# Seven-product scheme for a second up-projection chunk in the last three feed-forward layers, with its raw prefetch and row-form set-up

A Trainium2 kernel in Tile, reviewed for correctness before it was run.

## The reference

~~~python
import jax, jax.numpy as jnp
from jax import lax
import numpy as np
D_MODEL = 1024
BATCH = 1
SEQ = 256
DEPTH = 2
CHUNK = 64
N_MIXERS = 2
N_CONV_LAYERS = (DEPTH + 1) // 2
N_MLA_LAYERS = DEPTH // 2
D_FF = 2816
FFN_RES_WEIGHT = 0.5
CONV_WIDTH = 31
N_HEADS = 8
QK_NOPE = 128
QK_ROPE = 64
V_HEAD = 128
Q_LORA = 512
KV_LORA = 256
ROPE_THETA = 10000.0
Q_BLOCK = 128
RMS_EPS = 1e-6
POS_OFFSET_MAX = 65536
kernel_name = "hybrid_conformer_conv_mla_macaron"
def rmsnorm(x, g):
    xf = x.astype(jnp.float32)
    y = xf * lax.rsqrt(jnp.mean(xf * xf, axis=-1, keepdims=True) + RMS_EPS) * g.astype(jnp.float32)
    return y.astype(x.dtype)
def swiglu_ffn(h, w1, w3, w2):
    return (jax.nn.silu(h @ w1) * (h @ w3)) @ w2
def conv_module(h, w_pw1, w_dw, g_norm, w_pw2):
    u = h @ w_pw1
    a, b = jnp.split(u, 2, axis=-1)
    u = a * jax.nn.sigmoid(b)
    u = lax.conv_general_dilated(
        u, w_dw[:, None, :].astype(u.dtype), window_strides=(1,),
        padding=[(CONV_WIDTH - 1, 0)],
        dimension_numbers=("NWC", "WIO", "NWC"),
        feature_group_count=D_MODEL)
    u = jax.nn.silu(rmsnorm(u, g_norm))
    return u @ w_pw2
def apply_rope(x, cos, sin):
    half = x.shape[-1] // 2
    xf = x.astype(jnp.float32)
    x1, x2 = xf[..., :half], xf[..., half:]
    out = jnp.concatenate([x1 * cos - x2 * sin, x2 * cos + x1 * sin], axis=-1)
    return out.astype(x.dtype)
def mla(h, positions, w_a, g_q, g_kv, w_uq, w_ukv, w_o):
    a = h @ w_a
    c_q = rmsnorm(a[..., :Q_LORA], g_q)
    c_kv = rmsnorm(a[..., Q_LORA:Q_LORA + KV_LORA], g_kv)
    k_rope = a[..., Q_LORA + KV_LORA:]
    q = jnp.einsum("bsc,chd->bshd", c_q, w_uq)
    q_nope, q_rope = q[..., :QK_NOPE], q[..., QK_NOPE:]
    kv = jnp.einsum("bsc,chd->bshd", c_kv, w_ukv)
    k_nope, v = kv[..., :QK_NOPE], kv[..., QK_NOPE:]
    inv_freq = ROPE_THETA ** (-2.0 * jnp.arange(QK_ROPE // 2, dtype=jnp.float32) / QK_ROPE)
    ang = positions.astype(jnp.float32)[..., None] * inv_freq
    cos, sin = jnp.cos(ang), jnp.sin(ang)
    q_rope = apply_rope(q_rope, cos[:, :, None, :], sin[:, :, None, :])
    k_rope = apply_rope(k_rope, cos, sin)
    seq = h.shape[1]
    scale = (QK_NOPE + QK_ROPE) ** -0.5
    chunk_id = jnp.arange(seq) // CHUNK
    outs = []
    for blk in range(seq // Q_BLOCK):
        q0, q1 = blk * Q_BLOCK, (blk + 1) * Q_BLOCK
        s = (jnp.einsum("bqhd,bkhd->bhqk", q_nope[:, q0:q1], k_nope[:, :q1],
                        preferred_element_type=jnp.float32)
             + jnp.einsum("bqhr,bkr->bhqk", q_rope[:, q0:q1], k_rope[:, :q1],
                          preferred_element_type=jnp.float32)) * scale
        mask = chunk_id[q0:q1, None] >= chunk_id[None, :q1]
        s = jnp.where(mask[None, None], s, -jnp.inf)
        p = jax.nn.softmax(s, axis=-1).astype(v.dtype)
        outs.append(jnp.einsum("bhqk,bkhd->bqhd", p, v[:, :q1]))
    o = jnp.concatenate(outs, axis=1)
    return o.reshape(o.shape[0], seq, N_HEADS * V_HEAD) @ w_o
def setup_inputs(seed: int = 0) -> dict:
    key = jax.random.key(seed)
    ks = jax.random.split(key, 24)
    f32 = jnp.float32
    def w(k, shape, fan_in):
        return jax.random.normal(k, shape, f32) * (fan_in ** -0.5)
    def gain(k, shape):
        return 1.0 + 0.02 * jax.random.normal(k, shape, f32)
    x = jax.random.normal(ks[0], (BATCH, SEQ, D_MODEL), f32)
    offset = jax.random.randint(ks[1], (BATCH, 1), 0, POS_OFFSET_MAX, dtype=jnp.int32)
    positions = offset + jnp.arange(SEQ, dtype=jnp.int32)[None, :]
    return {
        "x": x,
        "positions": positions,
        "ffn_norm1": gain(ks[2], (DEPTH, D_MODEL)),
        "ffn1_w1": w(ks[3], (DEPTH, D_MODEL, D_FF), D_MODEL),
        "ffn1_w3": w(ks[4], (DEPTH, D_MODEL, D_FF), D_MODEL),
        "ffn1_w2": w(ks[5], (DEPTH, D_FF, D_MODEL), D_FF),
        "mix_norm": gain(ks[6], (DEPTH, D_MODEL)),
        "ffn_norm2": gain(ks[7], (DEPTH, D_MODEL)),
        "ffn2_w1": w(ks[8], (DEPTH, D_MODEL, D_FF), D_MODEL),
        "ffn2_w3": w(ks[9], (DEPTH, D_MODEL, D_FF), D_MODEL),
        "ffn2_w2": w(ks[10], (DEPTH, D_FF, D_MODEL), D_FF),
        "conv_w_pw1": w(ks[11], (N_CONV_LAYERS, D_MODEL, 2 * D_MODEL), D_MODEL),
        "conv_w_dw": w(ks[12], (N_CONV_LAYERS, CONV_WIDTH, D_MODEL), CONV_WIDTH),
        "conv_norm": gain(ks[13], (N_CONV_LAYERS, D_MODEL)),
        "conv_w_pw2": w(ks[14], (N_CONV_LAYERS, D_MODEL, D_MODEL), D_MODEL),
        "mla_w_a": w(ks[15], (N_MLA_LAYERS, D_MODEL, Q_LORA + KV_LORA + QK_ROPE), D_MODEL),
        "mla_q_norm": gain(ks[16], (N_MLA_LAYERS, Q_LORA)),
        "mla_kv_norm": gain(ks[17], (N_MLA_LAYERS, KV_LORA)),
        "mla_w_uq": w(ks[18], (N_MLA_LAYERS, Q_LORA, N_HEADS, QK_NOPE + QK_ROPE), Q_LORA),
        "mla_w_ukv": w(ks[19], (N_MLA_LAYERS, KV_LORA, N_HEADS, QK_NOPE + V_HEAD), KV_LORA),
        "mla_w_o": w(ks[20], (N_MLA_LAYERS, N_HEADS * V_HEAD, D_MODEL), N_HEADS * V_HEAD),
        "final_norm": gain(ks[21], (D_MODEL,)),
    }
def reference(x, positions, ffn_norm1, ffn1_w1, ffn1_w3, ffn1_w2, mix_norm, ffn_norm2,
              ffn2_w1, ffn2_w3, ffn2_w2, conv_w_pw1, conv_w_dw, conv_norm, conv_w_pw2,
              mla_w_a, mla_q_norm, mla_kv_norm, mla_w_uq, mla_w_ukv, mla_w_o, final_norm):
    h = x
    for i in range(DEPTH):
        h = h + FFN_RES_WEIGHT * swiglu_ffn(rmsnorm(h, ffn_norm1[i]), ffn1_w1[i], ffn1_w3[i], ffn1_w2[i])
        m = rmsnorm(h, mix_norm[i])
        j = i // N_MIXERS
        if i % N_MIXERS == 0:
            h = h + conv_module(m, conv_w_pw1[j], conv_w_dw[j], conv_norm[j], conv_w_pw2[j])
        else:
            h = h + mla(m, positions, mla_w_a[j], mla_q_norm[j], mla_kv_norm[j],
                        mla_w_uq[j], mla_w_ukv[j], mla_w_o[j])
        h = h + FFN_RES_WEIGHT * swiglu_ffn(rmsnorm(h, ffn_norm2[i]), ffn2_w1[i], ffn2_w3[i], ffn2_w2[i])
    return rmsnorm(h, final_norm)
_drawn_inputs = setup_inputs
def setup_inputs(seed=0):
    import zlib
    import numpy as np
    out = dict(_drawn_inputs(seed))
    spreads = {}
    factors = {'ffn_norm1': 4.755,
     'mix_norm': 4.206,
     'ffn_norm2': 5.764,
     'conv_norm': 3.963,
     'mla_q_norm': 8.0,
     'mla_kv_norm': 8.0,
     'final_norm': 2.762}
    for name, (base, spread) in spreads.items():
        noise = np.random.default_rng([zlib.crc32(name.encode()), seed]).standard_normal(out[name].shape)
        drawn = base * np.exp(spread * noise) if base else spread * noise
        out[name] = __import__('jax').numpy.asarray(drawn.astype(out[name].dtype))
    for name, factor in factors.items():
        out[name] = (out[name] * factor).astype(out[name].dtype)
    return out
~~~

## The kernel before

This version passed the check below.

Parts that the change does not touch are left out, as marked.

~~~python
import math
from contextlib import ExitStack
import numpy as np
import concourse.bass as bass
import concourse.tile as tile
from concourse import mybir
from concourse.masks import make_identity
from concourse._compat import with_exitstack
F32 = mybir.dt.float32
F32R = mybir.dt.float32r
BF16 = mybir.dt.bfloat16
I32 = mybir.dt.int32
AF = mybir.ActivationFunctionType
ALU = mybir.AluOpType
AX = mybir.AxisListType
P = 128
D = 1024
S = 256
NT = S // P
KT = D // P
DFF = 2816
NF = DFF // P
HB = 2048
CHUNK = 64
TAPS = 31
PAD = TAPS - 1
KP = TAPS + 1
H = 8
NOPE = 128
ROPE = 64
VH = 128
QL = 512
KVL = 256
THETA = 10000.0
EPS = 1e-6
RAW_BUFS = 4
W_BUFS = 5
WARM = 21
PIECES = 2
BEHIND = 6
SEVEN_UP = {0: (3,), 1: (3,), 2: (3,), 3: (3,)}
SEVEN_DOWN = (0, 1, 2, 3)
CONV_DVE = (0, 2, 4)
CONV_POOL = (1, 3)
CONV_FIRST = (0, 1)
CONV_PAIRS = 6
CONV_LAST = (5, 7)
CONV_HALVES = {(5, 0): 14, (7, 0): 31, (5, 1): 15, (7, 1): 17}
CONV_DIAG = 3
CONV_STEPS = ((0, 0), (1, 0), (0, 1), (1, 1), (2, None), (3, None), (4, None), (5, None), (6, None), (7, 0))
CONV_TILES = (0, 1, 2, 3, 4, 5, 6, 7)
CONV_ORDER = (0, 2, 1, 4, 3, 6, 5, 7)
SCALE = float((NOPE + ROPE) ** -0.5)
GCOL = {}
_n = 0
for _name, _w in (("ffn1_0", 8), ("ffn1_1", 8), ("mix_0", 8), ("mix_1", 8), ("ffn2_0", 8),
                  ("ffn2_1", 8), ("conv", 8), ("q", 4), ("kv", 2)):
    GCOL[_name] = _n
    _n += _w
NG = _n
def _parts(x, n, bits):
    out = []
    for _ in range(n):
        e = math.frexp(x)[1] - bits
        p = math.floor(x * 2.0 ** -e) * 2.0 ** e
        out.append(p)
        x -= p
    return out + [x]
@with_exitstack
def trunk(ctx: ExitStack, tc: tile.TileContext, x, xt, first, pos, invf, gfin, wdw,
          f1w13, f1w2, f2w13, f2w2, cw1, cw2, wa, wuq, wukv, wo, wpair, out):
    nc = tc.nc
    const = ctx.enter_context(tc.tile_pool(name="const", bufs=1))
    rawp = ctx.enter_context(tc.tile_pool(name="raw", bufs=RAW_BUFS))
    wp = ctx.enter_context(tc.tile_pool(name="w", bufs=W_BUFS))
    xp = ctx.enter_context(tc.tile_pool(name="x", bufs=1))
    tmp = ctx.enter_context(tc.tile_pool(name="tmp", bufs=2))
    small = ctx.enter_context(tc.tile_pool(name="small", bufs=4))
    dram = ctx.enter_context(tc.tile_pool(name="dram", bufs=1, space=bass.MemoryType.DRAM))
    ps = ctx.enter_context(tc.tile_pool(name="ps", bufs=1, space=bass.MemoryType.PSUM))
    n_uid = [0]
    def uid(s):
        n_uid[0] += 1
        return f"{s}_{n_uid[0]}"
    BANKS = {"A": 4, "B": 3, "C": 1}
    def bank(tag, name):
        return ps.tile([P, 512], F32, tag=tag, name=uid(name), bufs=BANKS[tag])
# ... lines 88 to 90 left out
    blocks = []
    conv_block = {}
    for i in range(2):
        for w13, w2 in ((f1w13, f1w2), (f2w13, f2w2)):
            n_ffn = 2 * i + (w13 is f2w13)
            for cc_ in range(5):
                if cc_ in SEVEN_UP.get(n_ffn, ()):
                    four = [w13[i, m, 2 * cc_ + a_] for a_ in range(2) for m in range(2)]
                    blocks += seven(four)
                    continue
                for m in range(2):
                    blocks += [w13[i, m, 2 * cc_ + a_] for a_ in range(2)]
            blocks += [w13[i, a_, 10] for a_ in range(2)]
            if n_ffn in SEVEN_DOWN:
                blocks += seven([w2[i, a_] for a_ in range(4)])
            blocks += [w2[i, a_] for a_ in range(4 if n_ffn in SEVEN_DOWN else 0, NF // 2)]
            if w13 is f1w13:
                if i == 0:
                    for m in (-1, -2, -3, -4, *CONV_TILES):
                        blocks += [cw2[-m - 1] if m < 0 else ("whole", cw1[m])]
                        conv_block[m] = len(blocks) - 1
                else:
                    blocks += [wa[0], wa[1], wa[2][:, :1280], wa[3][:, :1280]]
                    blocks += [wuq[2], wuq[0], wukv[0], wukv[1], wuq[1]]
                    blocks += [wo[a_] for a_ in range(H // 2)]
    loaded = []
    n_used = [0]
    ahead_of = {}
    def order(ins, first):
        tc.add_manual_dep(ins.ins, first.name, mybir.DependencyInfo(
            mybir.DependencyClass.NoSync, mybir.DependencyReason.DATA), reason="order")
    def behind(ins):
        for first in ahead_of.get(ins.ins.engine, [])[-BEHIND:]:
            order(ins, first)
    casts = {}
    thirds = {}
    turns = []
    last_read = [None]
    placed = []
    last_turn = [None]
    raws = {}
    def raw_to(last):
        while len(loaded) + len(raws) < last:
            src = blocks[len(loaded) + len(raws)]
            assert not isinstance(src, tuple)
            raw = rawp.tile([P, HB], F32, tag="raw", name=uid("raw"))
            raws[len(loaded) + len(raws)] = raw, nc.sync.dma_start(raw[:, :src.shape[-1]], src)
    def fetched(src, raw=None):
        if raw is None:
            raw = rawp.tile([P, HB], F32, tag="raw", name=uid("raw"))
        dma = nc.sync.dma_start(raw, src)
        if turns:
            order(dma, turns[-1].ins)
        return raw
    def load_seven(j, four, b, pieces):
        hi = wp.tile([P, HB], F32R, tag="hi", name=uid("hi"))
        lo = wp.tile([P, HB], F32R, tag="lo", name=uid("lo"))
        n = len(loaded)
        if j == 0:
            b["d"], b["y"], b["c"], b["x"] = (fetched(four[i]) for i in (2, 1, 0, 0))
            nc.gpsimd.dma_start(b["y"], four[3], accum_op=ALU.add)
            nc.gpsimd.dma_start(b["x"], four[1], accum_op=ALU.add)
        elif j == 3:
            nc.gpsimd.dma_start(b["x"], four[3], accum_op=ALU.add)
        elif j == 5:
            fetched(four[3], b["c"])
        elif j == 6:
            nc.gpsimd.dma_start(b["x"], four[2], accum_op=ALU.add)
        raw = b["xcdxycx"[j]]
        for i in range(pieces):
            c = slice(i * HB // pieces, (i + 1) * HB // pieces)
            casts[n, i] = (nc.scalar.copy(hi[:, c], raw[:, c]),
                           nc.vector.tensor_sub(lo[:, c], raw[:, c], hi[:, c].bitcast(F32)))
            for cast in casts[n, i]:
                behind(cast)
        return hi, lo
    def load(src, pieces=1):
        if isinstance(src, tuple) and src[0] == "seven":
            return load_seven(*src[1:], pieces)
        if isinstance(src, tuple):
            raw = rawp.tile([P, HB], F32, tag="raw", name=uid("raw"))
            nc.sync.dma_start(raw, src[1])
            return raw
        n = src.shape[-1]
        there = len(loaded) in raws
        raw = raws.pop(len(loaded))[0] if there else rawp.tile([P, HB], F32, tag="raw", name=uid("raw"))
        hi = wp.tile([P, HB], F32R, tag="hi", name=uid("hi"))
        lo = wp.tile([P, HB], F32R, tag="lo", name=uid("lo"))
        if there:
            pass
        elif len(loaded) < 7:
            for i in range(pieces if len(loaded) < 4 else 1):
                c = slice(i * n // pieces, (i + 1) * n // pieces) if len(loaded) < 4 else slice(n)
                fetch(raw[:, c], src[:, c])
        else:
            dma = nc.sync.dma_start(raw[:, :n], src)
            if turns:
                order(dma, turns[-1].ins)
        for i in range(pieces):
            c = slice(i * n // pieces, (i + 1) * n // pieces)
            low = nc.gpsimd if len(loaded) == conv_block[-4] else nc.vector
            casts[len(loaded), i] = (nc.scalar.copy(hi[:, c], raw[:, c]),
                                     low.tensor_sub(lo[:, c], raw[:, c], hi[:, c].bitcast(F32)))
            for cast in casts[len(loaded), i] if len(loaded) not in placed else ():
                behind(cast)
        return hi, lo
# ... lines 197 to 207 left out
    def load_ahead(ahead=W_BUFS - 2):
        load_to(min(len(blocks), n_used[0] + ahead))
    def load_to(last):
        while len(loaded) < last:
# ... lines 212 to 222 left out
    G = const.tile([P, NG], F32, name="G")
    h = [const.tile([P, D], F32, name=f"h{tb}") for tb in range(NT)]
    xk = wp.tile([P, HB], F32, tag="hi", name="xk").rearrange("p (k t) -> p k t", t=S)
    x0 = wp.tile([P, HB], F32, tag="lo", name="x0")
    nc.scalar.dma_start(x0[:, :S + NG], first)
    first_raw = [rawp.tile([P, HB], F32, tag="raw", name=uid("raw")) for _ in range(2)]
    first_dma = []
    def fetch(to, src):
        dma = nc.sync.dma_start(to, src)
        if first_dma:
            order(dma, first_dma[-1].ins)
        first_dma.append(dma)
    for k in range(KT):
        c = slice(k % 4 * 512, k % 4 * 512 + 512)
        fetch(first_raw[k // 4][:, c], blocks[k // 4][:, c])
        if k % 2 == 0 or k == 3:
            kx = slice(k, k + 2) if k > 3 else slice(max(k, 1), max(k, 1) + 1)
            fetch(xk[:, kx], xt[:, kx])
    ident = const.tile([P, P], F32, name="ident")
    make_identity(nc, ident)
    neghalf = const.tile([P, 1], F32, name="neghalf")
    nc.gpsimd.memset(neghalf, -0.5)
    eps = const.tile([P, 1], F32, name="eps")
    nc.gpsimd.memset(eps, EPS)
    nc.gpsimd.tensor_copy(G, x0[:, S:S + NG])
    nc.scalar.activation(const.tile([P, 1], F32, name="silu"), neghalf, AF.Silu)
    still = const.tile([P, 256], BF16, name="still")
    nc.vector.memset(still, 0.0)
    def keep_warm(n, tag="C", after=None):
        b = bank(tag, "warm")
        for _ in range(n):
            mm = nc.tensor.matmul(b[:, :256], still[:, :P], still, start=True, stop=True)
            if after is not None:
                order(mm, after.ins)
    keep_warm(WARM)
# ... lines 258 to 263 left out
    def sums_of_rows(x11, x12, x21, x22, first=None):
        sums = [(0, x22, x21, x22, ALU.subtract), (2, x21, x11, x21, ALU.subtract),
                (1, x11, x22, x11, ALU.subtract), (3, x12, x12, x11, ALU.add)]
        for n, out, left, right, op in sums:
            ins = nc.vector.tensor_tensor(out, left, right, op=op)
            if first is not None:
                order(ins, first.ins)
        return sorted(((n, out) for n, out, *_ in sums), key=lambda s: s[0])
    def whole_rows(xh, xl, after=()):
        x = rawp.tile([P, HB], F32, tag="raw", name=uid("xs")).rearrange("p (k t) -> p k t", t=S)
# ... lines 274 to 292 left out
    def seven_products(xh, xl, forms, banks, late={}):
# ... lines 294 to 308 left out
        kept = tmp.tile([P, 512], F32, tag="s", name=uid("p5"))
# ... lines 310 to 318 left out
        order(casts[n0 + 6, 0][1], add.ins)
        for high, low in gates[-2 * NT:-NT] if not late else ():
            order(low, casts[n0 + 2, PIECES - 1][1].ins)
        late_gates = []
        for high, low in gates[-NT:] if not late else ():
            late_gates.append((high, low))
        product(4, forms[2], c21, False)
# ... lines 326 to 339 left out
    def rstd(src, n, name, scale_in=1.0, after=(), both=False):
        ss = small.tile([P, 2], F32, tag="ss", name=uid("ss"))
        for i in range(2):
            squares(ss, src, n, i, scale_in, after if i or both else ())
        return power(ss, n, name)
    def squares(ss, src, n, i, scale_in=1.0, after=()):
        nh = n // 2
        junk = tmp.tile([P, 512], F32, tag="s", name=uid("junk"))
        sq = nc.scalar.activation(junk[:, :nh], src[:, i * nh:(i + 1) * nh], AF.Square, scale=scale_in,
                                  accum_out=ss[:, i:i + 1])
        for a in after:
            order(sq, a.ins)
        return sq
    def power(ss, n, name):
        ms = small.tile([P, 2], F32, tag="ms", name=uid("ms"))
        nc.gpsimd.tensor_tensor(ms[:, 0:1], ss[:, 0:1], ss[:, 1:2], op=ALU.add)
        nc.gpsimd.tensor_scalar(ms[:, 1:2], ms[:, 0:1], 1.0 / n, EPS, op0=ALU.mult, op1=ALU.add)
        r = small.tile([P, 1], F32, tag="r", name=uid(name))
        nc.gpsimd.tensor_tensor(r, ms[:, 1:2], neghalf, op=ALU.pow)
        return r
    def transposed(src, q, n, after=(), turned=None):
        b = bank("B", "tp")
        for j in range(n):
            tp = nc.tensor.transpose(b[:, j * P:(j + 1) * P], src[:, (q + j) * P:(q + j + 1) * P], ident)
            if turned is not None:
                turned.append(tp)
            for a in after:
                order(tp, a.ins)
        return b
    @urgent
    def split_rows(src, q, n, gcol, dh, dl, tb, after=(), low_after=(), turned=None,
                   lows=None):
        b = transposed(src, q, n, after, turned)
        for j in range(n):
            k = q + j
            g = G[:, gcol + k:gcol + k + 1]
            high = nc.scalar.activation(dh[:, k, tbs(tb)], b[:, j * P:(j + 1) * P], AF.Copy, scale=g)
        for j in range(n):
            k = q + j
            g = G[:, gcol + k:gcol + k + 1]
            low = nc.vector.scalar_tensor_tensor(dl[:, k, tbs(tb)], b[:, j * P:(j + 1) * P], g,
                                                 dh[:, k, tbs(tb)].bitcast(F32), op0=ALU.mult, op1=ALU.subtract)
            if lows is not None:
                lows.append(low)
            for a in low_after:
                order(low, a.ins)
        return high
    def turn_blocks(pool, src, n, tag, after=(), b=None):
        w = n * P
        t = pool.tile([P, 512], F32, tag=tag + "t", name=uid(tag + "t"), bufs=2)
        last_turn[0] = nc.vector.transpose(t[:, :w], src.rearrange("p (t j q) -> p j t q", t=n, q=32))
        d = dram.tile([P, w], F32, tag=tag + "d", name=uid(tag + "d"), bufs=4)
        dv = d.rearrange("(j p) (i c) -> i p j c", p=32, c=32 * n)
# ... lines 393 to 396 left out
        if b is None:
            b = pool.tile([P, 512], F32, tag=tag + "b", name=uid(tag + "b"), bufs=3 if tag == "g" else 2)
        last_read[0] = nc.sync.dma_start(b[:, :w], d)
        return b[:, :w].rearrange("p (i t q) -> p t i q", i=4, q=32)
    class Norm:
        def __init__(self, gname, half=False, turn_by_dma=None):
# ... lines 403 to 411 left out
            self.xh = xp.tile([P, KT, S], F32R, tag="Xh", name=uid("Xh"))
            self.xl = xp.tile([P, KT, S], F32R, tag="Xl", name=uid("Xl"))
# ... lines 414 to 423 left out
        def rms(self, tb):
            self.r[tb] = rstd(h[tb], D, "R", after=(self.high,) if self.first_ahead else
                              self.turned and (self.first_high,) if tb == 0 else (), both=tb and self.first_ahead)
            if self.half:
                r = small.tile([P, 1], F32, tag="rh", name=uid("rh"))
                nc.gpsimd.tensor_scalar(r, self.r[tb], 0.5, None, op0=ALU.mult)
                self.rh[tb] = r
        def early(self, i, apart=False):
# ... lines 432 to 443 left out
            elif i == 2:
                self.part(0, 1)
                self.rms(0)
            elif i == 3 and not self.pool:
                self.part(1, 0)
        def first_parts(self, i):
            self.first_cols.append(self.columns(self.first_turns[i], 1 - i, 0))
        @urgent
        def begin(self):
            if not self.both:
                raw_to(len(loaded) + RAW_BUFS - self.by_dram)
            first = [dma for raw, dma in raws.values()]
# ... lines 456 to 508 left out
    def first_rows(X):
        act_last = dve_last = None
        for i in range(2):
            loaded.append((wp.tile([P, HB], F32R, tag="hi", name=uid("hi")),
                           wp.tile([P, HB], F32R, tag="lo", name=uid("lo"))))
        for k in range(KT):
# ... lines 515 to 526 left out
            for ins in on_act:
                if act_last is not None:
                    order(ins, act_last.ins)
                act_last = ins
            for ins in on_dve:
                if dve_last is not None:
                    order(ins, dve_last.ins)
                dve_last = ins
    class Plain:
        def __init__(self, gname, act):
            self.col = GCOL[gname]
            self.x = xp.tile([P, KT, S], F32, tag="Xh", name=uid("Xp"))
            self.ss = [small.tile([P, 2], F32, tag="ss", name=uid("ss")) for _ in range(NT)]
            self.turned = []
            self.hn = xp.tile([P, NT, D], F32, tag="Xl", name=uid("hn"))
        @urgent
        def half(self, tb, i):
            sq = squares(self.ss[tb], h[tb], D, i)
            if tb == 0 and i == 1:
                self.sq = sq
                table = nc.scalar.activation(small.tile([P, 1], F32, tag="silu", name="sigm"), self.ss[0][:, 1:],
# ... lines 548 to 577 left out
    class Final:
        def __init__(self, act):
            self.gf = act.tile([P, D], F32, tag="gf", name="gf")
            order(nc.sync.dma_start(self.gf, gfin.partition_broadcast(P)), turns[-1].ins)
            root = nc.scalar.activation(small.tile([P, 1], F32, tag="silu", name="sqrt"), eps, AF.Sqrt)
# ... lines 583 to 587 left out
        def piece(self, tb, c):
            n = c.stop - c.start
            self.pieces += 1
            t = rows.tile([P, 512], F32, tag="hb" if self.pieces % 2 else "ht", name=uid("hg"), bufs=2)
            q = small.tile([P, 1], F32, tag="fq", name=uid("fq"))
            junk = tmp.tile([P, 512], F32, tag="s", name=uid("junk"))
# ... lines 594 to 597 left out
            if self.n[tb] < D:
                e = small.tile([P, 1], F32, tag="fe", name=uid("fe"))
# ... lines 600 to 602 left out
            r = small.tile([P, 1], F32, tag="r", name=uid("R"))
            m = small.tile([P, 1], F32, tag="ms", name=uid("ms"))
# ... lines 605 to 617 left out
    class Rows:
# ... lines 619 to 639 left out
        def finish(self, rh, make_next, act, apart=False):
# ... lines 641 to 659 left out
            for i, (tb, d) in enumerate(((0, 1), (0, 0), (1, 0), (1, 1)) if apart else
                                        ((0, 0), (0, 1), (1, 0), (1, 1))):
                halves = self.last and i == 3
                for o0, o1 in ((0, 256), (256, 512)) if halves else ((0, 512),):
                    o, f0 = (bank("B", "o")[:, :256], self.nk - 4) if halves else (self.o[tb, d], 0)
                    for a, part in enumerate(parts):
                        after = nxt.turned if i == 3 and a == 1 and rh is not None and not self.last else ()
                        after_last = (done, *(nxt.turned if i == 3 else ())) if rh is None and i and a else ()
                        mm = self.mm(part, nb - nl + a, tb, d, o, f0, self.nk, o0, o1, after, after_last)
# ... lines 669 to 686 left out
    def ffn(X, make_next, beside=lambda: None, apart=False):
        n = n_ffns[0]
        n_ffns[0] += 1
        with tc.tile_pool(name=uid("ffn"), bufs=1) as act:
            return ffn_in(act, X, make_next, beside, apart, SEVEN_UP.get(n, ()), n in SEVEN_DOWN)
    def ffn_in(act, X, make_next, beside, apart, seven_up, seven_down):
        down_sums, first_form = [], {}
        Gh = act.tile([P, NF, S], F32R, tag="Gh", name=uid("Gh"))
        Gl = act.tile([P, NF, S], F32R, tag="Gl", name=uid("Gl"))
        def turn(c, tb, w, g):
            n = w // P
            f = slice(4 * c, 4 * c + n)
            bv = turn_blocks(act, g[:, :w], n, "g", (), rows4[:, 2 * c + tb, :] if seven_down and c < 2 else None)
            gh = Gh[:, f, tbs(tb)].rearrange("p t (i q) -> p t i q", q=32)
            low = Gl[:, f, tbs(tb)].rearrange("p t (i q) -> p t i q", q=32)
            gates.append((nc.scalar.copy(gh, bv), nc.vector.tensor_sub(low, bv, gh.bitcast(F32))))
        def first_chunk(X, u):
            kn = HB // 512
            parts = weights(3, False)
            X.begin()
            parts += weights(1, False)
            X.weigh()
            for m in range(2):
                for tb in range(NT):
                    u[m, tb] = bank("A", "u")
            last = None
            groups = [(0, 0, (4, 5, 6, 7, 0, 1, 2, 3) if X.by_dram else range(8)), (1, 0, range(4)), (0, 1, range(8)), (1, 0, range(4, 8)), (1, 1, range(8))]
            if X.first_ahead:
                groups[1:4] = [(1, 0, range(8)), (0, 1, range(8))]
            for n, (m, tb, ks) in enumerate(groups):
                if n == 2:
                    X.late()
                elif n == 3:
                    load_ahead()
                for k in ks:
                    hi, lo = parts[2 * m + k // kn]
                    c = slice(k % kn * 512, k % kn * 512 + 512)
                    begins, ends = (k == ks[0], k == ks[-1]) if len(ks) == KT else (k == 0, k == KT - 1)
                    mm = mm3(u[m, tb], X.xh[:, k, tbs(tb)], X.xl[:, k, tbs(tb)], hi[:, c], lo[:, c], begins,
                             ends, (last,) if last is not None and k in (ks[0], 0) else ())
                    if k == 7 and ks[-1] == 3:
                        last = mm
                last = mm
        def down():
            z11, z21, z12, z22 = (rows4[:, n, :] for n in range(4))
            down_sums.extend(sums_of_rows(z11, z12, z21, z22, casts[n_used[0], 0][1] if X.whole else None))
            first_form.update(forms_of(down_sums[:1], *(act.tile([P, 2, S], F32R, tag=tag, name=uid(tag))
                                                        for tag in ("s1h", "s1l"))))
        for c in range(6):
            both = c == 5
            w = 256 if both else 512
            kn = HB // 512
            u = {}
            if c == 0 and X.pool:
                first_chunk(X, u)
            if seven_up and c == min(seven_up) - 2:
                after = [casts[5, PIECES - 1][1]] if X.whole else ()
                forms = forms_of(sums_of_rows(*whole_rows(X.xh, X.xl, after)), Gh[:, 14:], Gl[:, 14:])
            if both and seven_down:
                down()
            if c in seven_up:
                for key in ((0, 0), (0, 1), (1, 1), (1, 0)):
                    u[key] = bank("A", "u")
                seven_products(X.xh, X.xl, forms, {(tb, m): b for (m, tb), b in u.items()})
                beside()
                beside()
            for m in range(0 if u else 1 if both else 2):
                parts = weights(KT // kn, c > 0 or m > 0)
                before = None
                if X.whole and c == 0 and m == 0:
                    load_to(4)
                for tb in range(NT):
                    u[m, tb] = bank("A", "u")
                steps = [(k, tb) for k in range(KT) for tb in range(NT)]
                if not (X.whole and c == 0 and m == 0):
                    steps.sort(key=lambda t: (t[0] // kn, t[1]))
                if not X.whole and c == 0 and m == 0:
                    steps.sort(key=lambda t: t[1])
                if X.whole and c == 0 and m == 0:
                    steps = [(k, tb, kind) for k in range(KT) for kind in "hlx" for tb in range(NT)]
                elif X.whole and c == 0:
                    steps = [*((k, tb, kind) for i in (0, 2) for kind in ("hx", "l") for tb in range(NT)
                               for k in (i, i + 1)), *((k, tb, "lhx") for k, tb in steps[2 * kn:])]
                for i, (k, tb, *kinds) in enumerate(steps):
                    hi, lo = parts[k // kn]
                    j = k % kn
                    after = X.between if X.between and c == 0 and m == 0 and i == 2 else ()
                    args = (X.xh[:, k, tbs(tb)], X.xl[:, k, tbs(tb)], hi[:, j * 512:(j + 1) * 512],
                            lo[:, j * 512:(j + 1) * 512])
                    if not X.whole and c == 0 and m == 0 and i == KT:
                        after = (first_mm,)
                    if kinds and m == 0:
                        some(u[m, tb], kinds[0], *args, (k, kinds) == (0, ["h"]), (k, kinds) == (KT - 1, ["x"]))
                    elif kinds:
                        mm = some(u[m, tb], kinds[0], *args, (k, kinds[0]) == (0, "hx"), k == KT - 1)
                        if before is not None:
                            order(mm, before.ins)
                        before = mm if k < kn else None
                    else:
                        first_mm = mm3(u[m, tb], *args, k == 0, k == KT - 1, after)
# ... lines 787 to 798 left out
            for tb in range(NT):
                s = tmp.tile([P, 512], F32, tag="s", name=uid("s"))
                nc.scalar.activation(s[:, :w], u[0, tb][:, :w], AF.Silu, scale=X.r[tb])
                mul = urgent(nc.vector.tensor_mul) if c in seven_up or c + 1 in seven_up else nc.vector.tensor_mul
                mul(s[:, :w], s[:, :w], u[0, tb][:, w:] if both else u[1, tb])
                turn(c, tb, w, s)
        o = Rows(Gh, Gl, NF, make_next is Final, seven_down)
        if seven_down:
            both = (xp.tile([P, KT, S], F32R, tag=tag, name=uid("rows")) for tag in ("Xh", "Xl"))
# ... lines 808 to 818 left out
    def conv(X, make_next):
        with tc.tile_pool(name="conv", bufs=1) as act:
            return conv_in(act, X, make_next)
    def conv_in(act, X, make_next):
        ones = const.tile([P, P], F32, name="ones")
        nc.gpsimd.memset(ones, 1.0)
        V = act.tile([P, KT, PAD + S], F32, tag="V", name="V")
        nc.gpsimd.memset(V[:, :, :PAD], 0.0)
        VP = V[:, CONV_PAIRS, :].rearrange("p (g t) -> p g t", g=2)
        nc.gpsimd.memset(VP[:, 1, :PAD // 2], 0.0)
        Zh = act.tile([P, KT, S], F32R, tag="Zh", name="Zh")
        Zl = act.tile([P, KT, S], F32R, tag="Zl", name="Zl")
        diag = act.tile([P, CONV_DIAG, P], F32, tag="diag", name="diag")
# ... lines 832 to 836 left out
        def products(i, part, t, u, after=None):
            w = loaded[conv_block[i]]
            last_products.clear()
            for k in range(KT):
                c = slice(k * 2 * P + part * P, k * 2 * P + (part + 1) * P)
                mm = nc.tensor.matmul(u[:, t], w[:, c], X.x[:, k, t], start=(k == 0), stop=(k == KT - 1))
                if after is not None:
                    order(mm, after.ins)
                last_products.append(mm)
            return mm
        @urgent
        def sigmoid(gate, t):
            sg = tmp.tile([P, 512], F32, tag="s", name=uid("sg"))
# ... lines 850 to 864 left out
        for n, (i, tb) in enumerate(CONV_STEPS):
            t = every if tb is None else tbs(tb)
            load_to(conv_block[CONV_TILES[min(CONV_TILES.index(i) + 2, KT - 1)]] + 1)
            gate, u = bank("A", "gate"), bank("A", "u")
            mm = products(i, 1, t, gate, mm)
# ... lines 870 to 874 left out
        Y = xp.tile([P, KT, S], F32, tag="Xl", name="Y")
# ... lines 876 to 890 left out
        behind(nc.scalar.activation(small.tile([P, 1], F32, tag="silu", name="silu2"), neghalf, AF.Silu))
# ... lines 892 to 903 left out
        def taps_dve(k, j0, j1, t, there=None):
# ... lines 905 to 907 left out
            for j in range(j0, j1):
                v, w = V[:, k, j + t.start:j + t.stop], dw[:, k, j:j + 1]
                y = acc[(j - j0) % 2][:, c]
                if j == j0 + 1 and there is not None:
                    dve_first.append(nc.vector.scalar_tensor_tensor(y, v, w, there, op0=ALU.mult, op1=ALU.add))
                elif j - j0 < 2:
# ... lines 914 to 919 left out
        def taps_pool(k, j0, j1, t):
            if j1 - j0 < TAPS and k not in part:
                part[k] = act.tile([P, S], F32, name=uid("part"))
            if k not in odd:
                odd[k] = act.tile([P, S], F32, tag="odd", name=uid("odd"), bufs=2)
            y = [(part[k] if j1 - j0 < TAPS else Y[:, k, :])[:, t], odd[k][:, t]]
            for j in range(j0, j1):
# ... lines 927 to 930 left out
                else:
                    p = act.tile([P, S], F32, tag="prod", name=uid("prod"), bufs=6)
# ... lines 933 to 938 left out
        def square(k, t):
            if k not in sq:
                sq[k] = act.tile([P, S], F32, tag="sq", name=uid("sq"), bufs=8)
            return nc.scalar.activation(sq[k][:, t], Y[:, k, t], AF.Square)
        def total(k, tb):
            i = CONV_ORDER.index(k)
            if tb not in msb:
                msb[tb] = bank("B", "ms")
            return nc.tensor.matmul(msb[tb][:, :1], sq[k][:, tbs(tb)], ones[:, :1], start=(i == 0),
# ... lines 948 to 953 left out
        def normed(tb, after=()):
            ms = small.tile([P, 1], F32, tag="msc", name=uid("msc"))
            ms_ins = nc.scalar.activation(ms, msb[tb][:, :1], AF.Identity, scale=1.0 / D, bias=eps)
            rc = small.tile([P, 1], F32, tag="rc", name=uid("rc"))
# ... lines 958 to 963 left out
            for k in (range(0, 1), range(1, 2), range(2, 4), range(4, 6), range(6, 8)):
                z = act.tile([P, 2, 2, P], F32, tag="z", name=uid("z"), bufs=3)
# ... lines 966 to 982 left out
        for k in CONV_ORDER:
            if k not in CONV_LAST:
                square(k, every)
        def halves(tb, after=None):
# ... lines 987 to 1017 left out
        first_pool, first_prods = pool_last[-1], prods_last[-1]
        early = [k for k in CONV_ORDER if k not in CONV_LAST]
        mm = sums_of(0, early[:-1], mm)
        u_last = products(7, 0, tbs(1), last_u, mm)
# ... lines 1022 to 1082 left out
        nxt = None
        n_used[0] = max(conv_block.values()) + 1
        load_ahead()
        raw_to(len(loaded) + 1)
# ... lines 1087 to 1141 left out
    def rope_tables(first):
        pi = const.tile([P, NT], I32, name="pi")
        fetch(pi, pos)
        fr = const.tile([P, 32], F32, name="fr")
        fetch(fr, invf)
        pf = const.tile([P, NT], F32, name="pf")
        order(nc.vector.tensor_copy(pf, pi), first.ins)
        ang = const.tile([P, NT, 32], F32, name="ang")
# ... lines 1150 to 1154 left out
        k = const.tile(shape, F32, name="turns")
        nc.vector.tensor_scalar(k, a, 1.0 / (2 * math.pi), magic, op0=ALU.mult, op1=ALU.add)
        nc.vector.tensor_scalar(k, k, -magic, None, op0=ALU.add)
        kh = const.tile(shape, F32, name="turns_h")
        nc.vector.tensor_scalar(kh, k, 1.0 / 2048, magic, op0=ALU.mult, op1=ALU.add)
        nc.vector.tensor_scalar(kh, kh, -magic, 2048.0, op0=ALU.add, op1=ALU.mult)
        kl = const.tile(shape, F32, name="turns_l")
        nc.vector.tensor_sub(kl, k, kh)
        r = const.tile(shape, F32, name="red")
# ... lines 1164 to 1167 left out
        lim = 3.1415925
        nc.vector.tensor_scalar(r, r, -lim, lim, op0=ALU.max, op1=ALU.min)
        ra = const.tile(shape, F32, name="red_abs")
        nc.vector.tensor_scalar(ra, r, -1.0, None, op0=ALU.mult)
        nc.vector.tensor_max(ra, ra, r)
        nc.vector.tensor_scalar(ra, ra, -1.0, math.pi / 2, op0=ALU.mult, op1=ALU.add)
        cc = const.tile([P, NT, 2, 32], F32, name="cc")
        sn = const.tile([P, NT, 2, 32], F32, name="sn")
# ... lines 1176 to 1181 left out
    def rope(pool, dst, src, n, cc, sn, tb, after=()):
        w = n * 64
        t1, t2 = (pool.tile([P, w], F32, tag=f"rp{w}", name=uid("rp"), bufs=6 if n > 1 else 4) for _ in range(2))
        a = t1[:, :w].rearrange("p (n i f) -> p n i f", i=2, f=32)
        b = t2[:, :w].rearrange("p (n i f) -> p n i f", i=2, f=32)
        full = [P, n, 2, 32]
        turned = [nc.vector.tensor_tensor(a, src, cc[:, tb, :, :].unsqueeze(1).to_broadcast(full), op=ALU.mult)]
        for i in range(2):
            turned.append(nc.vector.tensor_tensor(b[:, :, i, :], src[:, :, 1 - i, :],
                                                  sn[:, tb, i, :].unsqueeze(1).to_broadcast([P, n, 32]), op=ALU.mult))
        for ins in turned:
# ... lines 1193 to 1195 left out
    def mla(X, make_next, cc, sn):
        with tc.tile_pool(name="mla", bufs=1) as act:
            return mla_in(act, X, make_next, cc, sn)
    def mla_in(act, X, make_next, cc, sn):
        R = X.r
        CQ = act.tile([P, H, S], F32R, tag="CQ", name="CQ")
        CQh, CQl = CQ[:, :4, :], CQ[:, 4:, :]
        CKh = act.tile([P, 2, S], F32R, tag="CKh", name="CKh")
        CKl = act.tile([P, 2, S], F32R, tag="CKl", name="CKl")
        KA = act.tile([P, S], F32R, tag="KA", name="KA")
        QA = {}
        KR = act.tile([P, 2, S], F32R, tag="KR", name="KR")
        QR = act.tile([P, 2, H // 2, S], F32R, tag="QR", name="QR")
# ... lines 1209 to 1216 left out
        def low(parts, w, tb, last):
            u = bank("A", "a")
            for n, a in enumerate((1, 0) if last is None else (0, 1)):
                hi, lo = parts[a]
                for j in range(4):
                    k = 4 * a + j
                    last_low[0] = mm3(u[:, :w], X.xh[:, k, tbs(tb)], X.xl[:, k, tbs(tb)], hi[:, j * w:(j + 1) * w],
                                      lo[:, j * w:(j + 1) * w], n + j == 0, n + j == 4,
                                      (last,) if last is not None and j == 0 else ())
                last = last_low[0]
            return u
        @urgent
        def squared(u, n, tb):
            ss = small.tile([P, 2], F32, tag="ss", name=uid("ss"))
            return ss, [squares(ss, u[:, :n], n, i, R[tb]) for i in range(2)]
        @urgent
        def normed(u, n, tb, ss, after=()):
            r2 = power(ss, n, "r2")
            rr = small.tile([P, 1], F32, tag="rr", name=uid("rr"))
            nc.gpsimd.tensor_tensor(rr, r2, R[tb], op=ALU.mult)
            cn = act.tile([P, n], F32, tag=f"cn{n}", name=uid("cn"), bufs=2)
# ... lines 1238 to 1241 left out
        def key_rope(u, tb):
            kx = act.tile([P, 64], F32, tag="kx", name=uid("kx"), bufs=2)
            nc.vector.tensor_scalar(kx, u[:, KVL:KVL + ROPE], R[tb], None, op0=ALU.mult)
            kd = act.tile([P, 2, 64], F32, tag="kd", name=uid("kd"), bufs=2)
# ... lines 1246 to 1275 left out
        KN = xp.tile([P, H, S], F32, tag="Xh", name="KN")
        QN = xp.tile([P, H, S], F32, tag="Xl", name="QN")
        VV = act.tile([P, NT, H * VH], F32, tag="VV", name="VV")
# ... lines 1279 to 1306 left out
        for tb in range(NT):
            q = act.tile([P, 512], F32, tag="cn512", name=uid("qrope"), bufs=2)
# ... lines 1309 to 1319 left out
        for tb in range(NT):
            b = transposed(qr[tb], 0, 4, (last,), turns_of[tb]).rearrange("p (j t) -> p j t", t=P)
            for parity in range(2):
# ... lines 1323 to 1325 left out
                both = act.tile([P, 512], F32R, tag="rp512", name=uid("QA"), bufs=6).rearrange("p (j t) -> p j t", t=P)
# ... lines 1327 to 1340 left out
        Oh = act.tile([P, H, S], F32R, tag="Oh", name="Oh")
        Ol = act.tile([P, H, S], F32R, tag="CQ", name="Ol")
        score_last, maxima, powers, scaled, copies, late = [], [], [], [], [], []
        def scores(hd):
# ... lines 1345 to 1347 left out
            for qb in range(NT):
# ... lines 1349 to 1351 left out
                for i, (rows_of, keys) in enumerate(three if qb == 0 else three[1:] + three[:1]):
                    mm = nc.tensor.matmul(sc[qb], rows_of, keys, start=i == 0, stop=i == 2)
                    if last is not None:
                        order(mm, last.ins)
                    last = mm
# ... lines 1357 to 1359 left out
        def softmax(sc):
            nm = small.tile([P, NT], F32, tag="nm", name=uid("nm"))
            sm = small.tile([P, NT], F32, tag="sm", name=uid("sm"))
            pr = act.tile([P, 3 * P], F32, tag="pr", name=uid("pr"), bufs=3)
# ... lines 1364 to 1376 left out
        def probs(pr):
            b = transposed(pr, 0, 3)
            pt = act.tile([P, 3 * P], F32, tag="ptT", name=uid("ptT"), bufs=2)
# ... lines 1380 to 1396 left out
        table = urgent(nc.scalar.activation)(small.tile([P, 1], F32, tag="silu", name="exp"), neghalf, AF.Exp)
# ... lines 1398 to 1427 left out
    dw = const.tile([P, KT, TAPS], F32, name="dw")
    apart = ExitStack()
    dpool = apart.enter_context(tc.tile_pool(name="pair", bufs=1))
    rows4 = const.tile([P, 4, 512], F32, name="rows4")
    dpair = [rows4.rearrange("p n (j c) -> p (n j) c", c=64), dpool.tile([P, KP, 64], F32, name="dpair")]
    wp2 = dpool.tile([P, 2, KP], F32, name="wpair")
    def diagonals():
# ... lines 1435 to 1438 left out
        for g in (1, 0):
# ... lines 1440 to 1444 left out
            if g == 1:
                while "down" not in stage:
                    yield
        nc.scalar.activation(ident2, ident2, AF.Copy, scale=wp2[:, 1, KP - 1:])
# ... lines 1449 to 1461 left out
    X = Norm("ffn1_0", half=True)
    first_rows(X)
    X.whole = True
    X = ffn(X, lambda act: Plain("mix_0", act), beside)
    for _ in todo:
        pass
    X = conv(X, lambda act: Norm("ffn2_0", half=True, turn_by_dma=rows))
    apart.close()
    X = ffn(X, lambda act: Norm("ffn1_1", half=True, turn_by_dma=rows), apart=True)
    X = ffn(X, lambda act: Norm("mix_1", turn_by_dma=rows), apart=True)
    cc, sn, _ = tables
    X = mla(X, lambda act: Norm("ffn2_1", half=True, turn_by_dma=rows), cc, sn)
# ... lines 1474 to 1538 left out
def build(shapes):
    import concourse.bacc as _bacc
    nc = _bacc.Bacc("TRN2", target_bir_lowering=False, num_devices=1, dynamic_dma_scratch_size=1024)
    args = [nc.dram_tensor(f"in_{n}", s, mybir.dt.from_np(np.dtype(d)), kind="ExternalInput").ap()
            for n, s, d in shapes]
    out = nc.dram_tensor("out", (S, D), F32, kind="ExternalOutput").ap()
# ... lines 1545 to 1554 left out
~~~

## The change

The up-projection of a feed-forward layer multiplies 2x2 blocks (two row tiles by two contraction halves, against w1 and w3). Seven block products can replace eight at the cost of some sums. So far only chunk 3 did this; now chunks 1 and 3 do it in the second, third and fourth layers, which saves TensorE work. The row forms are built once, during chunk 0, and both chunks share them. The raw prefetch stops where the seven-product weight blocks begin.

~~~diff
--- before.py
+++ after.py
@@ -37,9 +37,9 @@
 W_BUFS = 5
 WARM = 21
 PIECES = 2
 BEHIND = 6
-SEVEN_UP = {0: (3,), 1: (3,), 2: (3,), 3: (3,)}
+SEVEN_UP = {0: (3,), 1: (1, 3), 2: (1, 3), 3: (1, 3)}
 SEVEN_DOWN = (0, 1, 2, 3)
 CONV_DVE = (0, 2, 4)
 CONV_POOL = (1, 3)
 CONV_FIRST = (0, 1)
@@ -131,9 +131,10 @@
     raws = {}
     def raw_to(last):
         while len(loaded) + len(raws) < last:
             src = blocks[len(loaded) + len(raws)]
-            assert not isinstance(src, tuple)
+            if isinstance(src, tuple):
+                break
             raw = rawp.tile([P, HB], F32, tag="raw", name=uid("raw"))
             raws[len(loaded) + len(raws)] = raw, nc.sync.dma_start(raw[:, :src.shape[-1]], src)
     def fetched(src, raw=None):
         if raw is None:
@@ -738,9 +739,9 @@
             kn = HB // 512
             u = {}
             if c == 0 and X.pool:
                 first_chunk(X, u)
-            if seven_up and c == min(seven_up) - 2:
+            if seven_up and c == max(min(seven_up) - 2, 0):
                 after = [casts[5, PIECES - 1][1]] if X.whole else ()
                 forms = forms_of(sums_of_rows(*whole_rows(X.xh, X.xl, after)), Gh[:, 14:], Gl[:, 14:])
             if both and seven_down:
                 down()
~~~

## The check

The check is the build for the chip, then a run in the instruction-level simulator with its race detector on. The run must end, and the outputs must be finite and agree with the reference within bounds. The ways it can end:

A. it passes
B. a data race: two accesses to the same memory (SBUF, PSUM or DRAM) that nothing orders, a PSUM bank conflict among them
C. a semaphore race: a wait that different increments can meet, or an increment or clear that is not ordered with a wait and can change what the wait sees
D. deadlock or hang: instructions wait on each other for ever, whether the build finds the cycle, the simulator stops, or the run times out
E. NaN or inf turns up in an output or on the way
F. wrong values: finite, but they differ from the reference by more than the check allows
G. a read of memory that was never written or still holds another tile's data, or an access out of bounds
H. the build refuses the kernel: no space, an operand or instruction that the hardware rules do not allow, or a check of the builder such as low-precision accumulation
I. the chip stops the program with an error

## The review, before the run

**Row forms in `Gh[:, 14:]` and `Gl[:, 14:]`.** They are now written at c = 0, since `max(min(seven_up) - 2, 0)` is 0, and read by chunks 1 and 3. Gates write `f = slice(4 * c, 4 * c + n)`: chunks 0 to 2 write tiles 0–11, and chunk 3 writes 12–15 only after its products. Nothing overwrites the forms early. `first_chunk` precedes them in the trace and calls `X.begin()` and `X.late()`, so `X.xh` and `X.xl` should be written. Safe.

**Raw slots, `RAW_BUFS = 4`.** `first_chunk` ends with four blocks used, and its `load_ahead()` now loads j = 0, 1, 2 of chunk 1. At j = 0 all four slots go to d, y, c and x. The `whole_rows` tile is fifth in line. In `"xcdxycx"`, d is last read at j = 2. That cast needs a `hi` slot from chunk 0's second block, which chunk 0's matmuls free without needing the forms. The row tile then takes d's slot. Tight, but it closes.

**`raw_to` with `break`.** In `begin` it now prefetches at most block 3, and `load` tests `there` per block. The list `first` gets shorter; its use is not shown, a small risk.

**PSUM.** Chunk 1 takes four "A" banks. `kept` waits in tag "s" (two slots) behind chunk 0's tile, whose reader is the transpose. Same shape as the proven chunk 3.

**`rows4`.** Chunks 0 and 1 still write slots 0–3, read at c = 5. Unchanged.

**Numerics.** One more chunk of seven products in split fp32r adds little error. No new tag or larger tile is added, so space is unchanged.

**Manual order edges in `seven_products`.** This place deserves the least trust:

`for high, low in gates[-2 * NT:-NT] if not late else ():`
`    order(low, casts[n0 + 2, PIECES - 1][1].ins)`

`order(ins, first)` puts `ins` after `first`. With NT = 2 the slice is `gates[-4:-2]`. At c = 3 the list ends with chunks 1 and 2, so the edge holds back chunk 1's low parts. That is harmless, because chunks 2 and 3 do not need them.

At c = 1 only chunk 0 of this layer has appended its two gates. `gates` is shared by `ffn_in` and `seven_products`, so it lives in `trunk`. Neither `ffn` nor the visible part of `ffn_in` resets it. `gates[-4:-2]` is then the previous layer's chunk 5. Its low subtractions are told to run after the low cast of block n0 + 2 of the present layer.

Count the slots for that cast. Chunk 0 uses blocks 0–3 of the layer, so n0 is 4 and the cast is block 6. Tags "hi" and "lo" have `W_BUFS = 5` slots, so block 6 waits until block 1 is released. Block 1 is released after chunk 0's m = 0 matmuls. These need the rows of h, which need the previous layer's down projection. That projection reads `Gl` tiles 20–21, which the held-back low subtractions write.

The circle is: old chunk 5 low part → down projection → h → chunk 0 matmuls → slot for block 6 → cast of block 6 → old chunk 5 low part. A NoSync edge between two VectorE instructions still constrains the scheduler, so no order satisfies it. It arises first in the second layer, whose previous gates come from layer 0; the conv mixer in between only lengthens the path. The build should find it.

The edge would vanish only if a line not shown clears `gates` between layers; then `gates[-4:-2]` of a two-entry list is empty. The negative indices suit a list that only grows, and chunk 3 never needed a reset.

`late_gates` for chunk 0 point at this layer's own gates, which chunk 1's products do not need. No circle is visible there.

Chances: A 0.18, B 0.01, C 0.01, D 0.70, E 0.01, F 0.04, G 0.02, H 0.02, I 0.01.

Forecast: D.

## The result

The version deadlocked.

~~~text
DeadlockException: Deadlock detected!
Tile raw_241_1735 (needed by I-1736, InstDMACopy from kernel.py::173) is waiting for a slot of tag 'raw' of pool 'raw' (bufs=4); all of that tag's slots are held by raw_232_1700, raw_235_1708, raw_236_1710, raw_237_1712.
If the tiles on a line above must be live at the same time, raise bufs= for their tag or give some of them another tag.
  line 1552, in kernel: nc = build([(n, a.shape, a.dtype) for n, a in arrays.items()])
  line 1546, in build: with tile.TileContext(nc, schedule_with_timeline_sim=True) as tc:
~~~

## The repair

A later version passed the same check. Against the failing version:

~~~diff
--- before.py
+++ after.py
@@ -121,18 +121,19 @@
             mybir.DependencyClass.NoSync, mybir.DependencyReason.DATA), reason="order")
     def behind(ins):
         for first in ahead_of.get(ins.ins.engine, [])[-BEHIND:]:
             order(ins, first)
     casts = {}
     thirds = {}
     turns = []
     last_read = [None]
     placed = []
+    gates_from = [0]
     last_turn = [None]
     raws = {}
     def raw_to(last):
         while len(loaded) + len(raws) < last:
             src = blocks[len(loaded) + len(raws)]
             if isinstance(src, tuple):
                 break
             raw = rawp.tile([P, HB], F32, tag="raw", name=uid("raw"))
             raws[len(loaded) + len(raws)] = raw, nc.sync.dma_start(raw[:, :src.shape[-1]], src)
@@ -312,19 +313,19 @@
         for cast in late.values():
             order(cast, first.ins)
         product(1, rows(0, 0), c11, True)
         urgent(nc.scalar.copy)(c21, c11)
         product(2, rows(1, 0), c11, False, range(2))
         product(3, forms[1], c21, False)
         product(2, rows(1, 0), c11, False, range(2, 4))
         add = urgent(nc.vector.tensor_sub)(c12, kept, c21)
         order(casts[n0 + 6, 0][1], add.ins)
-        for high, low in gates[-2 * NT:-NT] if not late else ():
+        for high, low in gates[max(len(gates) - 2 * NT, gates_from[0]):-NT] if not late else ():
             order(low, casts[n0 + 2, PIECES - 1][1].ins)
         late_gates = []
         for high, low in gates[-NT:] if not late else ():
             late_gates.append((high, low))
         product(4, forms[2], c21, False)
         add = urgent(nc.vector.tensor_sub)(c22, kept, c21)
         product(5, forms[3], c12, False)
         for n, (high, low) in enumerate(late_gates):
             order(high, casts[n0 + 5 + n, PIECES - 1][0].ins)
@@ -686,18 +687,19 @@
     n_ffns = [0]
     gates = []
     def ffn(X, make_next, beside=lambda: None, apart=False):
         n = n_ffns[0]
         n_ffns[0] += 1
         with tc.tile_pool(name=uid("ffn"), bufs=1) as act:
             return ffn_in(act, X, make_next, beside, apart, SEVEN_UP.get(n, ()), n in SEVEN_DOWN)
     def ffn_in(act, X, make_next, beside, apart, seven_up, seven_down):
         down_sums, first_form = [], {}
+        gates_from[0] = len(gates)
         Gh = act.tile([P, NF, S], F32R, tag="Gh", name=uid("Gh"))
         Gl = act.tile([P, NF, S], F32R, tag="Gl", name=uid("Gl"))
         def turn(c, tb, w, g):
             n = w // P
             f = slice(4 * c, 4 * c + n)
             bv = turn_blocks(act, g[:, :w], n, "g", (), rows4[:, 2 * c + tb, :] if seven_down and c < 2 else None)
             gh = Gh[:, f, tbs(tb)].rearrange("p t (i q) -> p t i q", q=32)
             low = Gl[:, f, tbs(tb)].rearrange("p t (i q) -> p t i q", q=32)
             gates.append((nc.scalar.copy(gh, bv), nc.vector.tensor_sub(low, bv, gh.bitcast(F32))))
~~~

## Which parts matter

Each of these was run through the same check:

- only the part of the repair at lines 130 to 130 (from `last_turn = [None]`) of the failing version: deadlocked, as before
- the repair without its part at lines 321 to 321 (from `for high, low in gates[-2 * NT:-NT] if not late else ():`) of the failing version: deadlocked, as before
- the repair without its part at lines 695 to 695 (from `Gh = act.tile([P, NF, S], F32R, tag="Gh", name=uid("Gh"))`) of the failing version: deadlocked, as before

## Why

**The fault.** `SEVEN_UP` now runs `seven_products` at c = 1 in feed-forwards 1, 2 and 3. That function still executes these lines:

`for high, low in gates[-2 * NT:-NT] if not late else ():`
`order(low, casts[n0 + 2, PIECES - 1][1].ins)`

`gates` is one list for the whole trunk. Each chunk adds NT = 2 entries, so a feed-forward adds 12. At c = 1 of feed-forward 1 it holds 14, and `gates[-4:-2]` is entries 10 and 11. Those are chunk 5 of feed-forward 0, not an earlier chunk of the same feed-forward. At c = 3 the slice gave chunk 1 of the same feed-forward, which was harmless.

`order(ins, first)` puts `ins` after `first`. The two low subtractions of feed-forward 0's chunk 5 are therefore told to run after a low cast traced much later, in feed-forward 1.

**How the message arises.** Code order is: the chunk 5 low parts of feed-forward 0, its down projection, the conv block, then feed-forward 1 with the cast.

Counting down from line 130 (`last_turn = [None]`), kernel.py line 173 is `nc.sync.dma_start(raw, src[1])`, the load of a whole conv weight tile. So the waiter, raw_241_1735, is a `cw1` tile. The four holders carry lower numbers and come earlier.

The uid numbers fit this further. raw_232 followed by two names (`hi`, `lo`) is a plain block, which fits the last `cw2` block. 235, 236 and 237 are consecutive, as three whole tiles would be. 238 to 240 fit the `gate`, `u` and `sg` tiles of the first trip of `CONV_STEPS`. 241 is then the fourth whole tile, loaded on the second trip. Some lines in that stretch are left out, so this is a fit, not proof.

The three whole tiles are held until conv products have read them. Those need the norm of `h`, which needs feed-forward 0's down projection. That reads `Gl` tiles 20 and 21, from `slice(4 * c, 4 * c + n)` with c = 5 and n = 2, and these are what the held-back subtractions write. The cast they wait for reads a raw tile of feed-forward 1, which queues for the same tag behind all conv tiles. The circle closes through the four `raw` slots.

**The repair.** `gates_from[0] = len(gates)` marks where the current feed-forward's gates begin. The new bound `max(len(gates) - 2 * NT, gates_from[0])` is max(10, 12) = 12 in the case above, so `gates[12:-2]` is empty and the backward edge is never drawn. At c = 3 the list is six entries past the mark, so the bound picks the same two gates as before and the useful edge stays.

This is a cure. The edge was a NoSync ordering constraint that carried no data between those instructions.

The runs agree. The declaration alone changes nothing. Without the new slice the mark is unused. Without the assignment `gates_from[0]` stays 0 and the bound is again 10. Both of those runs deadlocked. The repair has only these three lines. Omitting just the declaration was not run; the other two use it.

The `break` in `raw_to` and the clamp `max(min(seven_up) - 2, 0)` are not the cause, since the repair edits neither. Raising `bufs=`, as the tool suggests, would leave the backward edge in place (not run).

**Not settled.** It is not shown why raw_232 stays held. Its casts may wait for `hi`/`lo` slots that unfinished down blocks hold, or for the instructions `behind` names. The line that sets `n0` is left out. Whether feed-forwards 2 and 3 would deadlock on their own was not run.

## On a chip

Nothing reached a chip, because the build stopped at the circle. If such an order were emitted with the same slot waits, the earlier subtraction would sit behind the later cast in VectorE's in-order queue and the kernel would hang. The page "Debugging Trainium Hangs" of the Trainium skill lists an unsatisfiable set of dependencies as a usual cause of kernel hangs.

## The review in hindsight

The forecast was right. The deciding step was to evaluate the negative slice at the new trip instead of the old one: "`gates[-4:-2]` is then the previous layer's chunk 5." It then asked who reads the `Gl` tiles that the held-back instructions write, and followed them round to the cast. It also named one thing that would remove the edge, a reset of the list between layers; the repair keeps the list and bounds the slice at a mark, which empties it at c = 1 in the same way.

The review placed the slot shortage at the `hi` and `lo` tags, at block 6 waiting for block 1. The tool named the `raw` tag instead, on a conv weight load. The review's raw-slot paragraph looked only at chunks 0 and 1 of one feed-forward and concluded "Tight, but it closes", which the repaired version, with the same four slots, does not contradict. It called the conv mixer a stretch that "only lengthens the path". The conv tiles come earlier in code than feed-forward 1 and pass through the same four raw slots, so a stalled down projection can fill that tag before feed-forward 1 is reached. The visible list of `blocks` and `RAW_BUFS = 4` would have shown that. The cause and the letter do not change.

## What to carry to other kernels

When a change makes a routine run at an earlier loop trip, evaluate every relative index into a list that grows across calls, such as `gates[-4:-2]`, at the first new trip. It may reach back into the previous call's entries. For each manual ordering edge, check that the instruction told to wait is not something the awaited one needs, through data or through a slot of a pool. The tag a deadlock message names can be where the circle surfaces; here the cure was removing a wrong edge, with no buffer added.
